# A change to a kernel

A Trainium2 kernel in raw Bass. Each change is traced through the code before it is run; then its result is given, and at the end why.

## The inputs

From the reference program:

~~~python
D_MODEL = 1024
BATCH = 1
SEQ = 256
DEPTH = 2
HEAD_DIM = 64
CHUNK = 64
Q_BLOCK = 128
N_HEADS_A = 8
N_HEADS_B = 8
N_HEADS_C = 8
N_HEADS_D = 8
N_KV_D = 2
LEFT_CHUNKS_C = 8
REL_CLIP = 128
WINDOW_D = 128
WINDOW_CHUNKS_D = WINDOW_D // CHUNK
D_FF = 2816
D_PLE = 256
EPS = 1e-6
NEG = -1e30
A_W = N_HEADS_A * HEAD_DIM
B_W = N_HEADS_B * HEAD_DIM
C_W = N_HEADS_C * HEAD_DIM
D_W = N_HEADS_D * HEAD_DIM
KV_W = N_KV_D * HEAD_DIM
MIX_EVEN = A_W + B_W
MIX_ODD = C_W + D_W
IN_EVEN = 3 * A_W + N_HEADS_A + 3 * B_W
IN_ODD = 3 * C_W + D_W + 2 * KV_W
kernel_name = 'hybrid_streaming_fox_sb_chunk_swa'
_drawn_inputs = setup_inputs
def setup_inputs(seed: int = 0) -> dict:
    key = jax.random.key(seed)
    ks = jax.random.split(key, 24)
    f32 = jnp.float32
    ne = (DEPTH + 1) // 2
    no = DEPTH // 2
    def w(k, shape, fan_in):
        return jax.random.normal(k, shape, f32) * fan_in ** -0.5
    def gain(k, shape):
        return 1.0 + 0.01 * jax.random.normal(k, shape, f32)
    return {
        'x': jax.random.normal(ks[0], (BATCH, SEQ, D_MODEL), f32),
        'p': jax.random.normal(ks[1], (DEPTH, BATCH, SEQ, D_PLE), f32),
        'ln_ffn1': gain(ks[2], (DEPTH, D_MODEL)),
        'w_ffn1_gu': w(ks[3], (DEPTH, D_MODEL, 2 * D_FF), D_MODEL),
        'w_ffn1_down': w(ks[4], (DEPTH, D_FF, D_MODEL), D_FF),
        'ln_mix': gain(ks[5], (DEPTH, D_MODEL)),
        'w_in_even': w(ks[6], (ne, D_MODEL, IN_EVEN), D_MODEL),
        'b_forget': 1.0 + 5.0 * jax.random.uniform(ks[7], (ne, N_HEADS_A), f32),
        'w_out_even': w(ks[8], (ne, MIX_EVEN, D_MODEL), MIX_EVEN),
        'w_in_odd': w(ks[9], (no, D_MODEL, IN_ODD), D_MODEL),
        'rel_bias': 0.1 * jax.random.normal(ks[10], (no, N_HEADS_C, 2 * REL_CLIP + 1), f32),
        'sinks': 0.5 * jax.random.normal(ks[11], (no, N_HEADS_D), f32),
        'w_out_odd': w(ks[12], (no, MIX_ODD, D_MODEL), MIX_ODD),
        'ln_ffn2': gain(ks[13], (DEPTH, D_MODEL)),
        'w_ffn2_gu': w(ks[14], (DEPTH, D_MODEL, 2 * D_FF), D_MODEL),
        'w_ffn2_down': w(ks[15], (DEPTH, D_FF, D_MODEL), D_FF),
        'ln_ple': gain(ks[16], (DEPTH, D_MODEL)),
        'w_ple_gate': w(ks[17], (DEPTH, D_MODEL, D_MODEL), D_MODEL),
        'w_ple_proj': w(ks[18], (DEPTH, D_PLE, D_MODEL), D_PLE),
        'ln_final': gain(ks[19], (D_MODEL,)),
    }
def setup_inputs(seed=0):
    import zlib
    import numpy as np
    out = dict(_drawn_inputs(seed))
    spreads = {}
    factors = {'ln_ffn1': 8.0,
     'ln_mix': 8.0,
     'rel_bias': 31.774,
     'sinks': 7.806,
     'ln_ffn2': 8.0,
     'ln_ple': 64.0,
     'ln_final': 32.215}
    for name, (base, spread) in spreads.items():
        noise = np.random.default_rng([zlib.crc32(name.encode()), seed]).standard_normal(out[name].shape)
        drawn = base * np.exp(spread * noise) if base else spread * noise
        out[name] = __import__('jax').numpy.asarray(drawn.astype(out[name].dtype))
    for name, factor in factors.items():
        out[name] = (out[name] * factor).astype(out[name].dtype)
    return out
~~~

## The kernel

This version passes the check below. Parts that the changes do not touch are left out, as marked.

~~~python
from contextlib import ExitStack
import concourse.bass as bass
from concourse import mybir
ALU = mybir.AluOpType
ACT = mybir.ActivationFunctionType
AX_X = mybir.AxisListType.X
F32 = mybir.dt.float32
F32R = mybir.dt.float32r
BF16 = mybir.dt.bfloat16
I32 = mybir.dt.int32
P = 128
D_MODEL, SEQ, D_FF, D_PLE, DEPTH = 1024, 256, 2816, 256, 2
HD = 64
HEADS = 8
# ... lines 15 to 17 left out
KD = D_MODEL // P
KF = D_FF // P
KPLE = D_PLE // P
TOK = SEQ // P
EPS = 1e-6
BIG = 1e30
RING = 4
CH = KD * 256
CH_DOWN = (KF // 2) * P
LOGITS = 3 * P
MAGIC = 0x5F3759DF
NO_SIGN = 0x7FFFFFFF
SCALE = HD ** -0.5
class Phase:
    def __init__(self, kind, layer, which, c0, chunks, units):
        self.kind, self.layer, self.which, self.c0, self.chunks = kind, layer, which, c0, chunks
        self.unit = units
def plan():
    phases, c = [], 0
    for layer in range(DEPTH):
        for kind, which, chunks, unit in (
            ("gu", 0, 2 * KF // 2, CH // 2), ("down", 0, 2 * KD, CH_DOWN // 2),
            ("in", 0, 12 if layer == 0 else 9, CH // 2), ("out", 0, 4, CH // 2),
            ("gu", 1, 2 * KF // 2, CH // 2), ("down", 1, 2 * KD, CH_DOWN // 2),
            ("proj", 0, 1, CH // 2), ("gate", 0, 4, CH // 2),
        ):
# ... lines 44 to 46 left out
def in_tiles(layer):
    tiles = []
    chunk = 0
    for group in range(2):
        neg = not (layer == 0 and group == 1)
        scale = -SCALE if neg else SCALE
        if layer == 1 and group == 1:
            tiles.append((chunk, 0, "k", 4, 1.0))
            for t in range(TOK):
                tiles.append((chunk, P, "vd", t, 1.0))
            chunk += 1
            for j in range(2):
                for n in range(2):
                    tiles.append((chunk, n * P, "q", 4 + 2 * j + n, scale))
                chunk += 1
            break
        for what in "qkv":
            for j in range(2):
                for n in range(2):
                    if what == "v":
                        tiles.append((chunk, 0, "v", (group, j, n), 1.0))
                    else:
# ... lines 69 to 74 stand in the diff
        if ph.kind == "down":
            ends += [T + r // 2 + 1 for r in range(ph.chunks)]
            T += KD
        elif ph.kind == "in":
            tiles = in_tiles(ph.layer)
# ... lines 80 to 87 stand in the diff
    return ends
def trunk(nc, x, p, ln_ffn1, w_ffn1_gu, w_ffn1_down, ln_mix, w_in_even, b_forget, w_out_even, w_in_odd,
          rel_bias, sinks, w_out_odd, ln_ffn2, w_ffn2_gu, w_ffn2_down, ln_ple, w_ple_gate, w_ple_proj,
          ln_final, out):
    phases, n_chunks = plan()
    n_ffn = 0
    for ph in phases:
        if ph.kind == "gu":
# ... lines 96 to 101 left out
    with ExitStack() as ctx:
        def sb(name, shape, dt):
            return ctx.enter_context(nc.sbuf_tensor(name, shape, dt))
        def sem(name):
            return ctx.enter_context(nc.semaphore(name))
        xT = sb("xT", [P, KD, SEQ], F32)
# ... lines 108 to 110 left out
        with ExitStack() as region:
            osp = region.enter_context(nc.sbuf_tensor("osp", [P, KD, 2, SEQ], F32R))
            qT = region.enter_context(nc.sbuf_tensor("qT", [P, 8, SEQ], F32))
            kT = region.enter_context(nc.sbuf_tensor("kT", [P, 8, SEQ], F32))
            vN = region.enter_context(nc.sbuf_tensor("vN", [P, TOK, 2 * GROUP_W], F32))
            onat = region.enter_context(nc.sbuf_tensor("onat", [P, 2, TOK, P], F32))
        with ExitStack() as region:
            hankel = region.enter_context(nc.sbuf_tensor("hankel", [P, HEADS, 257], F32))
        with ExitStack() as region:
            xin = region.enter_context(nc.sbuf_tensor("xin", [P, TOK, D_MODEL], F32))
            gin = region.enter_context(nc.sbuf_tensor("gin", [P, P], F32))
            proj = region.enter_context(nc.sbuf_tensor("proj", [P, KD, SEQ], F32))
            yT = region.enter_context(nc.sbuf_tensor("yT", [P, KD, SEQ], F32))
            yN = region.enter_context(nc.sbuf_tensor("yN", [P, TOK, D_MODEL], F32))
            rel_sb = region.enter_context(nc.sbuf_tensor("rel_sb", [HEADS, 3 * P], F32))
        hff = sb("hff", [P, KF, 2, SEQ], F32R)
        with ExitStack() as region:
# ... lines 128 to 133 stand in the diff
        probsT = sb("probsT", [P, 2, LOGITS], F32)
        bias_swa = sb("bias_swa", [P, 2, LOGITS], F32)
        mask_causal = sb("mask_causal", [P, LOGITS], F32)
# ... lines 137 to 146 left out
        silu = sb("silu", [P, SEQ], F32)
        hidden = sb("hidden", [P, SEQ], F32)
        tile_b = sb("tile_b", [P, 2, SEQ], F32)
        tile_s = sb("tile_s", [P, SEQ], F32)
        sq = sb("sq", [P, 2, SEQ], F32)
        sqsum = sb("sqsum", [P, SEQ], F32)
        rstd = sb("rstd", [P, SEQ], F32)
        rdiag = sb("rdiag", [P, TOK, P], F32)
        var = sb("var", [P, 2], F32)
        nhalf = sb("nhalf", [P, 2], F32)
        rcol = sb("rcol", [P, 2], F32)
        rtmp = sb("rtmp", [P, 2], F32)
# ... lines 159 to 170 left out
        ps = ctx.enter_context(nc.psum_tensor("ps", [P, 8, 512], F32))
        BANK_OT, BANK_S, BANK_PT, BANK_O = 3, 4, 6, 7
        BANK_COL, BANK_ROW = 7, 6
# ... lines 174 to 176 left out
        tile_done = sem("tile_done")
        in_x, in_g, in_p, in_small = sem("in_x"), sem("in_g"), sem("in_p"), sem("in_small")
        in_rel, rel_out, rel_back, rel_ext = sem("in_rel"), sem("rel_out"), sem("rel_back"), sem("rel_ext")
        consts = sem("consts")
        dist_abs, dist_done = sem("dist_abs"), sem("dist_done")
        gains_t, gains_ready = sem("gains_t"), sem("gains_ready")
        gu_b, gu_sum, gu_norm = sem("gu_b"), sem("gu_sum"), sem("gu_norm")
        gu_silu, gu_prod, gu_hi, gu_lo = sem("gu_silu"), sem("gu_prod"), sem("gu_hi"), sem("gu_lo")
        tb_ready, ts_ready = sem("tb_ready"), sem("ts_ready")
        resid, xs_hi, xs_lo = sem("resid"), sem("xs_hi"), sem("xs_lo")
        sq_ready, sq_added = sem("sq_ready"), sem("sq_added")
        col_done, row_done = sem("col_done"), sem("row_done")
        nstep, rcol_ready, rdiag_ready, rstd_ready = sem("nstep"), sem("rcol_ready"), sem("rdiag_ready"), sem("rstd_ready")
        qkv_ready = sem("qkv_ready")
        wf_hi, wf_lo, fl_done, f_step, f_act = sem("wf_hi"), sem("wf_lo"), sem("fl_done"), sem("f_step"), sem("f_act")
        fcum_done, fk_done, bias_ready = sem("fcum_done"), sem("fk_done"), sem("bias_ready")
        f_biased = sem("f_biased")
        chunk_bias = sem("chunk_bias")
        swa_bias = sem("swa_bias")
        k_swapped = sem("k_swapped")
        scores_done, logits_ready = sem("scores_done"), sem("logits_ready")
        exp_done, pt_done, pt_ready = sem("exp_done"), sem("pt_done"), sem("pt_ready")
        sb_abs, sb_e, sb_log, sb_sp, incl_done, sb_a = sem("sb_abs"), sem("sb_e"), sem("sb_log"), sem("sb_sp"), sem("incl_done"), sem("sb_a")
        pv_done, o_step, o_ready = sem("pv_done"), sem("o_step"), sem("o_ready")
# ... lines 201 to 207 stand in the diff
            return 4 * (f // 2 % 2) + f % 2
        def gain(norm, m):
            col = (norm % 4) * DEPTH * KD + (norm // 4) * KD + m if norm < 4 * DEPTH else 4 * DEPTH * KD + m
            return gains[:, col:col + 1]
        def stream(norm):
            return xsB if norm == 4 else xsA
# ... lines 214 to 217 left out
        def head_q(g):
            _, group, h = heads[g]
            r = HD * (h % 2)
            return slice(r, r + HD), 4 * group + h // 2
# ... lines 222 to 226 left out
        def head_v(g):
            layer, group, h = heads[g]
# ... lines 229 to 234 stand in the diff
            at = [n for n, (_, _, what, idx, _) in enumerate(IN_TILES[layer]) if want(what, idx)]
            return len(IN_TILES[0]) * layer + max(at) + 1
        def weight_source(ph, r):
            i = ph.layer
            if ph.kind == "gu":
# ... lines 240 to 242 left out
            if ph.kind == "down":
                w = (w_ffn1_down, w_ffn2_down)[ph.which]
                m, half = r
# ... lines 246 to 260 left out
        def _(sp):
            def load(ph, r, c, lap=0):
# ... lines 263 to 265 left out
                dst = raw[:, c % RING, 0:k * n].rearrange("p (k n) -> p k n", k=k)
                sp.dma_start(dst, weight_source(ph, r)).then_inc(landed[c % RING], 16)
            x_rows = x[0].rearrange("(t p) d -> p t d", p=P)
            for t in range(TOK):
                sp.dma_start(xin[:, t, :], x_rows[:, t, :]).then_inc(in_x, 16)
            for n, g in enumerate((ln_ffn1, ln_mix, ln_ffn2, ln_ple)):
                rows = DEPTH * KD
                sp.dma_start(gin[n * rows:(n + 1) * rows, :], g.rearrange("l (k p) -> (l k) p", p=P)).then_inc(in_g, 16)
            sp.dma_start(gin[4 * DEPTH * KD:(4 * DEPTH + 1) * KD, :], ln_final.rearrange("(k p) -> k p", p=P)).then_inc(in_g, 16)
            for ph in phases:
                c0 = ph.c0
                if ph.kind == "gu":
                    for r in range(RING):
                        load(ph, (r // 2, r % 2), c0 + r)
                    with sp.Fori(0, (ph.chunks - RING - 2) // RING) as i:
                        for r in range(RING):
                            load(ph, (2 * i + (r + RING) // 2, r % 2), c0 + RING + r, lap=i)
                    for r in range(ph.chunks - 2, ph.chunks):
                        load(ph, (r // 2, r % 2), c0 + r)
                elif ph.kind == "down":
                    with sp.Fori(0, ph.chunks // RING) as i:
                        for r in range(RING):
                            load(ph, (2 * i + r // 2, r % 2), c0 + r, lap=i)
                else:
# ... lines 290 to 299 stand in the diff
            def const(ins):
                made[0] += 1
# ... lines 302 to 366 left out
        def _(act):
# ... lines 368 to 379 left out
            def advance(to):
                while ptr[0] < min(to, 2 * n_chunks):
                    split_unit(ptr[0], phase_of(ptr[0]))
                    ptr[0] += 1
# ... lines 384 to 394 left out
            def gate_up(ph):
                T0, F0, c0 = state["T"], ph.F0, ph.c0
# ... lines 397 to 417 left out
                state["bank"] = 0
            def second_half(bank, n=SEQ):
                T, E = state["T"], state["E"]
                act.wait_ge(tile_done, T + 1)
                if E >= 2:
                    act.wait_ge(ts_ready, E - 1)
                act.activation(tile_b[:, E % 2, 0:n], ps[:, bank, n:2 * n], ACT.Copy).then_inc(tb_ready, 1)
                state["T"] += 1
                state["E"] += 1
# ... lines 427 to 450 stand in the diff
            act.dma_start(rel_scratch.ap(), rel_sb[:]).then_inc(rel_out, 16)
            advance(2 * RING)
            def down(ph, norm):
# ... lines 454 to 460 stand in the diff
                    src = bass.AP(rel_scratch, 0, [[1, P], [3 * P, HEADS], [1, 257]])
# ... lines 462 to 468 stand in the diff
                    else:
                        advance(2 * (c + RING))
                    last = chunk
                    if ph.layer == 1 and what == "k" and idx == 4:
# ... lines 473 to 475 left out
                    if ph.layer == 0 and n == 0:
                        nc.scalar.preload_act_table_set("natural_log_exp_and_others")
                        act.wait_ge(f_step, 4)
                        act.activation(fa[:], fa[:], ACT.Exp, scale=-1.0).then_inc(f_act, 1)
                        act.wait_ge(f_act, 1)
                        act.activation(fa[:], fa[:], ACT.Ln, bias=1.0).then_inc(f_act, 1)
            def attention(layer):
                first = 2 * HEADS * layer
                n = 2 * HEADS
                for i in range(n + 3):
                    g = first + i
                    if i < n:
                        s, b = g % 2, soft_no[g]
                        if not is_sb[g]:
                            for t in range(TOK):
                                act.wait_ge(logits_ready, 2 * b + t + 1)
                                sl = slice(0, P) if t == 0 else slice(P, LOGITS)
                                act.activation(probs[:, s, sl], probs[:, s, sl], ACT.Exp, bias=negmax[:, s, t:t + 1],
                                               scale=-1.0, accum_out=rowsum[:, g % 4, t:t + 1]).then_inc(exp_done, 1)
# ... lines 495 to 499 left out
                        else:
                            k = stick_no[g]
                            act.wait_ge(sb_abs, k + 1)
                            act.activation(probs[:, s], probs[:, s], ACT.Exp, scale=-1.0).then_inc(sb_e, 1)
# ... lines 504 to 511 left out
                    if 3 <= i and (g - 3) % 2 == 1:
                        pair = (g - 3) // 2
                        act.wait_ge(ot_done, pair + 1)
                        act.activation(osp[:, pair % KD, 0, :], ps[:, BANK_OT, 0:SEQ], ACT.Copy).then_inc(os_hi, 1)
            def mixer_out(ph, norm):
                act.wait_ge(o_ready, 2 * HEADS * (ph.layer + 1))
                act.dma_start(pin[:], p[ph.layer, 0].rearrange("(t p) d -> p t d", p=P)).then_inc(in_p, 16)
                for m in range(KD):
                    second_half(m % 4)
                    advance(2 * (ph.c0 + m // 2 + RING) + m % 2)
# ... lines 522 to 538 stand in the diff
                    gate_up(ph)
                elif ph.kind == "down":
                    down(ph, norm)
                    norm += 1
                elif ph.kind == "in":
                    mixer_in(ph)
                    attention(ph.layer)
                elif ph.kind == "out":
# ... lines 547 to 554 stand in the diff
            def split_unit(u, ph, lap=0):
                c, half = u // 2, u % 2
                s, n = c % RING, ph.unit
                sl = slice(half * n, (half + 1) * n)
                dve.wait_ge(hi, u + 1 + 2 * RING * lap)
                dve.tensor_tensor(wsp[:, s, 1, sl], raw[:, s, sl], wsp[:, s, 0, sl].bitcast(F32), ALU.subtract).then_inc(lo, 1)
            def phase_of(u):
                return [ph for ph in phases if ph.c0 <= u // 2][-1]
            def advance(to):
                while ptr[0] < min(to, 2 * n_chunks):
                    split_unit(ptr[0], phase_of(ptr[0]))
                    ptr[0] += 1
            state = {"T": 0, "E": 0, "n": 0, "o": 0}
            def hidden_step(F, b, f, units):
                dve.wait_ge(gu_b, F + 1)
                dve.tensor_tensor(gate_n[:], ps[:, b:b + 3:2, 0:SEQ], tile_b[:], ALU.add).then_inc(gu_sum, 1)
                dve.wait_ge(gu_sum, F + GU_START + 1)
                dve.tensor_tensor(gate_n[:], gate_n[:], rstd[:].unsqueeze(1).broadcast_to([P, 2, SEQ]), ALU.mult).then_inc(gu_norm, 1)
# ... lines 573 to 601 left out
            def add_halves(bank, dst=None, n=SEQ):
                T, E = state["T"], state["E"]
                dve.wait_ge(tb_ready, E + 1)
                if dst is None and n_qkv[0]:
                    dve.wait_ge(qkv_ready, n_qkv[0])
                dve.tensor_tensor(tile_s[:, 0:n] if dst is None else dst, ps[:, bank, 0:n], tile_b[:, E % 2, 0:n],
                                  ALU.add).then_inc(ts_ready, 1)
                state["T"] += 1
                state["E"] += 1
                dve.wait_ge(ts_ready, E + 1)
            def low_part(norm, m):
                R = KD * norm + m
                if norm == 8:
                    return
                dve.wait_ge(xs_hi, R + 1)
                xs = stream(norm)
                dve.wait_ge(resid, R + 1)
                dve.scalar_tensor_tensor(xs[:, m, 1, :], xT[:, m], gain(norm, m), xs[:, m, 0, :].bitcast(F32),
                                         ALU.mult, ALU.subtract).then_inc(xs_lo, 1)
            def inverse_root(norm):
                def step(ins):
                    state["n"] += 1
                    ins.then_inc(nstep, 1)
                    dve.wait_ge(nstep, state["n"])
                dve.wait_ge(col_done, norm + 1)
                step(dve.tensor_scalar(var[:], ps[:, BANK_COL, 0:TOK], 1.0 / D_MODEL, EPS, ALU.mult, ALU.add))
# ... lines 628 to 637 stand in the diff
                    dve.tensor_scalar(rdiag[:, t], ident[:], rcol[:, t:t + 1], None, ALU.mult).then_inc(rdiag_ready, 1)
                dve.wait_ge(row_done, norm + 1)
# ... lines 640 to 646 stand in the diff
            dve.tensor_copy(gains[:], ps[:, 6, 0:(4 * DEPTH + 1) * KD]).then_inc(gains_ready, 1)
            dve.wait_ge(gains_ready, 1)
# ... lines 649 to 655 stand in the diff
            dve.wait_ge(wf_hi, 1)
# ... lines 657 to 663 stand in the diff
                    dve.scalar_tensor_tensor(xT[:, m], tile_s[:], 0.5, xT[:, m], ALU.mult, ALU.add).then_inc(resid, 1)
# ... lines 665 to 671 stand in the diff
                dve.tensor_copy(fa[:], fp[:, :, 1, :]).then_inc(f_step, 1)
                dve.wait_ge(f_step, 2)
                for t in range(TOK):
                    last = dve.tensor_tensor(fl[:, t], fp[:, t, 0, :], fa[:, t], ALU.add)
                last.then_inc(f_step, 1)
                dve.wait_ge(f_step, 3)
                for t in range(TOK):
                    last = dve.scalar_tensor_tensor(fl[:, t], fl[:, t], rcol[:, t:t + 1], bf[:], ALU.mult, ALU.add)
                last.then_inc(f_biased, 1)
                dve.wait_ge(f_biased, 1)
                dve.tensor_scalar(fa[:].bitcast(I32), fl[:].bitcast(I32), NO_SIGN, None, ALU.bitwise_and).then_inc(f_step, 1)
                dve.wait_ge(f_act, 2)
                dve.scalar_tensor_tensor(logf[:], fl[:], 0.0, fa[:], ALU.min, ALU.subtract).then_inc(f_step, 1)
            def mixer_in(ph, norm):
                last = None
                base = len(IN_TILES[0]) * ph.layer
# ... lines 688 to 696 stand in the diff
                        dst = (qT if what == "q" else kT)[:, idx, :]
                        dve.scalar_tensor_tensor(dst, tile_s[:], scale, rstd[:], ALU.mult, ALU.mult).then_inc(qkv_ready, 1)
                    elif what == "v":
                        group, j, t = idx
                        dve.tensor_scalar(vN[:, t, GROUP_W * group + 256 * j:GROUP_W * group + 256 * (j + 1)], tile_s[:],
                                          rcol[:, t:t + 1], None, ALU.mult).then_inc(qkv_ready, 1)
                    else:
                        dve.tensor_scalar(vN[:, idx, GROUP_W:GROUP_W + P], tile_s[:, 0:P], rcol[:, idx:idx + 1], None,
                                          ALU.mult).then_inc(qkv_ready, 1)
                    n_qkv[0] += 1
# ... lines 707 to 712 stand in the diff
                        dve.wait_ge(f_step, 6)
                    if ph.layer == 0 and 4 <= n < 4 + HEADS:
# ... lines 715 to 717 left out
                        dve.scalar_tensor_tensor(bias[:, h, 0:P], fk[:, 0:P], fcum[:, 0, h:h + 1], mask_causal[:, 0:P],
                                                 ALU.subtract, ALU.add)
                        dve.scalar_tensor_tensor(bias[:, h, P:], fk, fcum[:, 1, h:h + 1], mask_causal[:, P:],
                                                 ALU.subtract, ALU.add).then_inc(bias_ready, 1)
            def attention(layer):
# ... lines 723 to 726 left out
                for i in range(n + 3):
                    g = first + i
                    s = g % 2
                    if i < n:
                        _, group, h = heads[g]
                        dve.wait_ge(scores_done, g + 1)
                        S = ps[:, BANK_S + s, 0:LOGITS]
# ... lines 734 to 757 left out
                    if 2 <= i <= n + 1:
                        q = g - 2
                        _, group, h = heads[q]
                        O = ps[:, BANK_O, 0:TOK * HD].rearrange("p (t d) -> p t d", t=TOK)
# ... lines 762 to 768 left out
                        else:
                            def step(ins):
                                state["o"] += 1
                                ins.then_inc(o_step, 1)
                                dve.wait_ge(o_step, state["o"])
# ... lines 774 to 781 left out
                            for t in range(TOK):
                                last = dve.tensor_scalar(dst[:, t], O[:, t], rinv[:, slot, t:t + 1], None, ALU.mult)
                            last.then_inc(o_ready, 1)
                    if i < n and is_sb[g]:
                        dve.wait_ge(sb_log, stick_no[g] + 1)
                        dve.scalar_tensor_tensor(probs[:, s], S, 0.0, probs[:, s], ALU.max, ALU.add).then_inc(sb_sp, 1)
# ... lines 788 to 792 left out
            def mixer_out(ph, norm):
                for m in range(KD):
                    add_halves(m % 4)
                    dve.tensor_tensor(xT[:, m], tile_s[:], xT[:, m], ALU.add).then_inc(resid, 1)
                    advance(2 * (ph.c0 + m // 2 + RING) + m % 2)
                    low_part(norm, m)
# ... lines 799 to 819 stand in the diff
                    inverse_root(norm - 1)
                    gate_up(ph)
                elif ph.kind == "down":
                    down(ph, norm)
                    norm += 1
                elif ph.kind == "in":
                    mixer_in(ph, norm - 1)
                    attention(ph.layer)
                elif ph.kind == "out":
# ... lines 829 to 843 stand in the diff
            reader = {}
            def reuse(bank):
                if bank in reader:
                    pe.wait_ge(*reader[bank])
            def product(bank, weights, moving, first, last, ready=None):
                whi, wlo = weights
                if ready is not None:
                    pe.wait_ge(*ready)
                if last:
                    pe.matmul(ps[:, bank, 0:SEQ], wlo, moving[:, 0, :], start=False, stop=False, skip_group_check=True)
                mm = pe.matmul(ps[:, bank, :], whi, moving[:], start=first, stop=last)
                if not last:
                    pe.matmul(ps[:, bank, 0:SEQ], wlo, moving[:, 0, :], start=False, stop=False, skip_group_check=True)
                return mm
            def chunk_w(slot, k, col, width=256):
                base = k * width + col
                return wsp[:, slot, 0, base:base + P], wsp[:, slot, 1, base:base + P]
            def tile8(bank, slot, col, xs, xs_base=None, sem_=None):
                for k in range(KD):
                    ready = (sem_, xs_base + k + 1) if xs_base is not None else None
                    mm = product(bank, chunk_w(slot, k, col), xs[:, k], k == 0, k == KD - 1, ready)
                mm.then_inc(tile_done, 1)
                return mm
            def column_sums(norm):
                pe.wait_ge(sq_added, KD * (norm + 1))
                if norm == 2:
                    pe.wait_ge(o_ready, 2 * HEADS)
                if norm == 6:
                    pe.wait_ge(o_ready, 4 * HEADS)
                for t in range(TOK):
                    mm = pe.matmul(ps[:, BANK_COL, t:t + 1], sqsum[:, t * P:(t + 1) * P], cumtri[:, 2 * P - 1:2 * P],
                                   start=True, stop=True)
                mm.then_inc(col_done, 1)
# ... lines 877 to 883 left out
            def chunk_ready(c, lap=0):
                pe.wait_ge(lo, 2 * c + 2 + 2 * RING * lap)
# ... lines 886 to 911 left out
            def done_tile(bank):
                state["E"] += 1
                reader[bank] = (ts_ready, state["E"])
# ... lines 915 to 937 left out
            def token_tile(bank, n, t, xs, weights):
                for k in range(KD):
# ... lines 940 to 943 left out
                    mm = pe.matmul(bank[:, 0:2 * n], xs[:, k, 0, t * P:(t + 1) * P], w, start=k == 0, stop=k == KD - 1)
# ... lines 945 to 948 left out
            def forget_logits(xs):
                pe.wait_ge(wf_lo, 1)
                for t in range(TOK):
                    mm = token_tile(ps[:, BANK_O, 2 * HEADS * t:2 * HEADS * (t + 1)], HEADS, t, xs, lambda k: wf[:, :, k, :])
                mm.then_inc(fl_done, 1)
# ... lines 954 to 964 left out
                pe.matmul(ps[:, bank, 0:SEQ], logf[:, 0, h:h + 1].broadcast_to([P, P]), cumtri[:], start=False, stop=True,
                          skip_group_check=True).then_inc(fk_done, 1)
# ... lines 967 to 973 stand in the diff
                        tile8(bank, c % RING, col, xs, KD * norm if n == 0 else None, xs_lo)
                    else:
                        t, w = (idx[2], 256) if what == "v" else (idx, P)
                        view = wsp[:, c % RING, :, 0:KD * 256].rearrange("p s (k n) -> p s k n", k=KD)
                        token_tile(ps[:, bank, :], w, t, xs, lambda k: view[:, :, k, col:col + w]).then_inc(tile_done, 1)
# ... lines 979 to 984 stand in the diff
                    if ph.layer == 0 and n == 3:
                        forget_sums()
# ... lines 987 to 991 left out
            def scores(g):
                layer, group, h = heads[g]
                s, (rows, qt), kt = g % 2, head_q(g), head_k(g)
                S = ps[:, BANK_S + s]
# ... lines 996 to 1000 left out
                if not is_sb[g]:
                    for t, sl, keys in ((0, slice(0, P), P), (1, slice(P, LOGITS), SEQ)):
                        mm = pe.matmul(S[:, sl], qT[rows, qt, t * P:(t + 1) * P], kT[rows, kt, 0:keys], start=True, stop=True)
                else:
# ... lines 1005 to 1007 left out
                    mm = pe.matmul(S[:, 2 * P:LOGITS], kT[rows, kt, P:SEQ], qT[rows, qt, P:SEQ], start=False, stop=True,
# ... lines 1009 to 1026 left out
            def values(g):
# ... lines 1028 to 1035 left out
                O = ps[:, BANK_O]
# ... lines 1037 to 1069 left out
            def mixer_out(ph):
                for m in range(KD):
                    bank, c = m % 4, ph.c0 + m // 2
                    chunk_ready(c)
                    reuse(bank)
                    tile8(bank, c % RING, (m % 2) * P, osp, KD * ph.layer if m == 0 else None, os_lo)
                    done_tile(bank)
                    if m == 5:
                        pe.wait_ge(in_p, 16 * (ph.layer + 1))
                        for k in range(KPLE):
                            for t in range(TOK):
# ... lines 1081 to 1105 stand in the diff
            pe.transpose(ps[:, 6, 0:G], gin[0:G, :], ident[0:G, 0:G]).then_inc(gains_t, 1)
            pe.wait_ge(in_x, 16 * TOK)
            for m in range(KD):
                if m >= 4:
                    pe.wait_ge(resid, m - 3)
                for t in range(TOK):
                    mm = pe.transpose(ps[:, m % 4, t * P:(t + 1) * P], xin[:, t, m * P:(m + 1) * P], ident[:])
                mm.then_inc(tile_done, 1)
                reader[m % 4] = (resid, m + 1)
            norm = 0
            for n, ph in enumerate(phases):
# ... lines 1117 to 1121 left out
                elif ph.kind == "in":
                    mixer_in(ph, norm)
                    attention(ph.layer, norm)
                elif ph.kind == "out":
                    mixer_out(ph)
                    norm += 1
# ... lines 1128 to 1143 stand in the diff
def kernel(**inputs):
    import numpy as _np
# ... lines 1146 to 1150 left out
    for name in _INS:
        a = _np.ascontiguousarray(inputs[name])
        arrays[f"in_{name}_dram"] = a
        args.append(nc.dram_tensor(f"in_{name}_dram", a.shape, _mybir.dt.from_np(a.dtype), kind="ExternalInput").ap())
    args.append(nc.dram_tensor("out_0_dram", (1, SEQ, D_MODEL), _mybir.dt.float32, kind="ExternalOutput").ap())
# ... lines 1156 to 1158 left out
~~~

## The check

Each version is built for the chip and then run in the instruction-level simulator with its race detector on. The run must end, and the outputs must be finite and agree with the reference within bounds. A version can fail by a data race, a semaphore race, a deadlock, NaN or inf, wrong values, a read of memory that it has not written, or a refusal by the build. The simulator fills memory that was never written with NaN and refuses most reads of bytes that still belong to an earlier tile.

## Change 1, to the kernel above

~~~diff
--- before.py
+++ after.py
@@ -69,6 +69,10 @@
                         tiles.append((chunk, n * P, what, 4 * group + 2 * j + n, scale if what == "q" else 1.0))
                 chunk += 1
     return tiles
+PLE_TILES = [("p", 0), ("p", 1), ("g", 0), ("p", 2), ("p", 3), ("g", 1), ("g", 2), ("p", 4), ("p", 5), ("g", 3),
+             ("p", 6), ("p", 7), ("g", 4), ("g", 5), ("g", 6), ("g", 7)]
+def ple_bank(kind, m):
+    return m % 4 if kind == "g" else 4 + m % 2
 def chunk_ends(phases):
     ends, T = [], KD
     for ph in phases:
@@ -80,8 +84,10 @@
             ends += [T + sum(t[0] <= r for t in tiles) for r in range(ph.chunks)]
             T += len(tiles)
         elif ph.kind == "proj":
-            ends.append(T + KD)
-            T += KD
+            ends.append(T + PLE_TILES.index(("p", KD - 1)) + 1)
+        elif ph.kind == "gate":
+            ends += [T + PLE_TILES.index(("g", 2 * r + 1)) + 1 for r in range(ph.chunks)]
+            T += len(PLE_TILES)
         else:
             ends += [T + 2 * r + 2 for r in range(ph.chunks)]
             T += 2 * ph.chunks
@@ -128,6 +134,7 @@
             xsB = region.enter_context(nc.sbuf_tensor("xsB", [P, KD, 2, SEQ], F32R))
         with ExitStack() as region:
             pin = region.enter_context(nc.sbuf_tensor("pin", [P, TOK, D_PLE], F32))
+            region.enter_context(nc.sbuf_tensor("pin_pad", [P, 6 * 2 * SEQ - TOK * D_PLE], F32))
             psp = region.enter_context(nc.sbuf_tensor("psp", [P, KPLE, 2, SEQ], F32R))
         bias = sb("bias", [P, HEADS, LOGITS], F32)
         probs = sb("probs", [P, 2, LOGITS], F32)
@@ -201,7 +208,7 @@
         ot_done, os_hi, os_lo = sem("ot_done"), sem("os_hi"), sem("os_lo")
         p_t, p_hi, p_lo = sem("p_t"), sem("p_hi"), sem("p_lo")
         proj_ready, g_norm, g_sig, g_prod = sem("proj_ready"), sem("g_norm"), sem("g_sig"), sem("g_prod")
-        y_ready, y_out, stored = sem("y_ready"), sem("y_out"), sem("stored")
+        y_ready, y_turned, y_low, y_high, stored = sem("y_ready"), sem("y_turned"), sem("y_low"), sem("y_high"), sem("stored")
         N_CONSTS = 21
         GU_START = 2
         def gu_bank(f):
@@ -229,6 +236,7 @@
             return GROUP_W * group + HD * (h // 4 if layer == 1 and group == 1 else h)
         IN_TILES = [in_tiles(layer) for layer in range(DEPTH)]
         FIRST_SLOT = (12, 8)
+        PLE_UNITS = {"p": (1, 1, 1, 0, 0, 0, 0, 1), "g": (0, 1, 0, 0, 1, 2, 2, 0)}
         def in_bank(n):
             return n % 4 if n < 8 else (n - 8) % 3
         def qkv_count(layer, want):
@@ -290,10 +298,12 @@
                     for r in range(ph.chunks):
                         load(ph, r, c0 + r)
             out_rows = out[0].rearrange("(t p) d -> p t d", p=P)
-            for t in range(TOK):
-                sp.wait_ge(y_out, 2 * (t + 1))
-                sp.dma_start(out_rows[:, t, :], yN[:, t, :]).then_inc(stored, 16)
-            sp.wait_ge(stored, 16 * TOK)
+            for half, written in enumerate((y_low, y_high)):
+                for t in range(TOK):
+                    sp.wait_ge(written, t + 1)
+                    sl = slice(512 * half, 512 * (half + 1))
+                    sp.dma_start(out_rows[:, t, sl], yN[:, t, sl]).then_inc(stored, 16)
+            sp.wait_ge(stored, 2 * 16 * TOK)
         @block.gpsimd
         def _(pool):
             made = [0]
@@ -427,24 +437,25 @@
             def new_stream(norm, m):
                 R = KD * norm + m
                 act.wait_ge(resid, R + 1)
-                if norm == 8:
-                    act.activation(yT[:, m], xT[:, m], ACT.Copy, scale=gain(norm, m)).then_inc(y_ready, 1)
-                else:
+                if norm < 8:
                     act.activation(stream(norm)[:, m, 0, :], xT[:, m], ACT.Copy, scale=gain(norm, m)).then_inc(xs_hi, 1)
                 if R >= 2:
                     act.wait_ge(sq_added, R - 1)
                 act.activation(sq[:, R % 2], xT[:, m], ACT.Square).then_inc(sq_ready, 1)
+                if norm == 8:
+                    act.activation(yT[:, m], xT[:, m], ACT.Copy, scale=gain(norm, m)).then_inc(y_ready, 1)
             for t in range(1):
                 act.dma_start(wf_raw[:], w_in_even[0].rearrange("(k p) n -> p k n", p=P)[:, :, 3 * GROUP_W:3 * GROUP_W + HEADS]).then_inc(in_small, 16)
                 act.dma_start(bf[:], b_forget.broadcast_to([P, HEADS])).then_inc(in_small, 16)
                 act.dma_start(nsink[:], sinks.broadcast_to([P, HEADS])).then_inc(in_small, 16)
                 act.wait_ge(consts, N_CONSTS)
                 act.dma_start(rel_sb[:, 0:2 * REL_CLIP + 1], rel_bias[0]).then_inc(in_rel, 16)
-            advance(4)
             state["T"] += KD
             act.wait_ge(gains_ready, 1)
             for m in range(KD):
                 new_stream(0, m)
+                if m >= KD - 4:
+                    advance(m + 5 - KD)
             act.wait_ge(in_small, 48)
             act.activation(wf[:, 0], wf_raw[:], ACT.Copy).then_inc(wf_hi, 1)
             act.wait_ge(rel_ext, 1)
@@ -454,7 +465,8 @@
                 for m in range(KD):
                     second_half(m % 2)
                     new_stream(norm, m)
-                    advance(2 * (ph.c0 + 2 * m + 6))
+                    if m < KD - 1:
+                        advance(2 * (ph.c0 + 2 * m + 6))
             def mixer_in(ph):
                 if ph.layer == 1:
                     act.wait_ge(tile_done, state["T"])
@@ -462,7 +474,7 @@
                     act.dma_start(hankel[:], src).then_inc(rel_back, 16)
                 last = None
                 for n, (chunk, col, what, idx, scale) in enumerate(IN_TILES[ph.layer]):
-                    second_half(n % 3, P if what == "vd" else SEQ)
+                    second_half(in_bank(n), P if what == "vd" else SEQ)
                     c = ph.c0 + chunk
                     if chunk == last:
                         advance(2 * (c + RING) + 1)
@@ -522,17 +534,18 @@
                     new_stream(norm, m)
                 act.wait_ge(p_t, ph.layer + 1)
                 act.activation(psp[:, :, 0, :], ps[:, 5, :].rearrange("p (k t) -> p k t", k=KPLE), ACT.Copy).then_inc(p_hi, 1)
-            def ple(ph_proj, ph_gate, norm):
+            def ple(ph_proj, norm):
                 layer = ph_proj.layer
-                for m in range(KD):
-                    second_half(m % 4)
-                advance(2 * (ph_proj.c0 + RING + 1))
-                for m in range(KD):
-                    second_half(m % 4)
-                    advance(2 * (ph_gate.c0 + m // 2 + RING) + m % 2)
-                    act.wait_ge(g_norm, KD * layer + m + 1)
-                    act.activation(silu[:], tile_s[:], ACT.Sigmoid).then_inc(g_sig, 1)
-                    new_stream(norm, m)
+                advance(2 * (ph_proj.c0 + 2))
+                for kind, m in PLE_TILES:
+                    second_half(ple_bank(kind, m))
+                    if kind == "g":
+                        act.wait_ge(g_norm, KD * layer + m + 1)
+                        act.activation(silu[:], tile_s[:], ACT.Sigmoid).then_inc(g_sig, 1)
+                        if m:
+                            new_stream(norm, m - 1)
+                    advance(ptr[0] + PLE_UNITS[kind][m])
+                new_stream(norm, KD - 1)
             norm = 1
             for n, ph in enumerate(phases):
                 if ph.kind == "gu":
@@ -547,8 +560,12 @@
                     mixer_out(ph, norm)
                     norm += 1
                 elif ph.kind == "proj":
-                    ple(ph, phases[n + 1], norm)
+                    ple(ph, norm)
                     norm += 1
+            act.wait_ge(rcol_ready, 9)
+            for t in range(TOK):
+                act.wait_ge(y_turned, TOK + t + 1)
+                act.activation(yN[:, t, 512:1024], ps[:, t, :], ACT.Copy, scale=rcol[:, t:t + 1]).then_inc(y_high, 1)
         @block.vector
         def _(dve):
             ptr = [0]
@@ -628,10 +645,15 @@
                 step(dve.tensor_scalar(rcol[:].bitcast(I32), var[:].bitcast(I32), 1, None, ALU.logical_shift_right))
                 step(dve.tensor_scalar(rcol[:].bitcast(I32), rcol[:].bitcast(I32), -1.0, float(MAGIC), ALU.mult, ALU.add))
                 step(dve.tensor_scalar(nhalf[:], var[:], -0.5, None, ALU.mult))
-                for _ in range(3):
+                for _ in range(2):
                     step(dve.tensor_tensor(rtmp[:], rcol[:], rcol[:], ALU.mult))
                     step(dve.tensor_tensor(rtmp[:], rtmp[:], nhalf[:], ALU.mult))
                     step(dve.scalar_tensor_tensor(rcol[:], rtmp[:], 1.5, rcol[:], ALU.add, ALU.mult))
+                step(dve.tensor_tensor(rtmp[:], rcol[:], rcol[:], ALU.mult))
+                step(dve.tensor_tensor(rtmp[:], rtmp[:], nhalf[:], ALU.mult))
+                last = dve.scalar_tensor_tensor(rcol[:], rtmp[:], 1.5, rcol[:], ALU.add, ALU.mult)
+                last.then_inc(rcol_ready, 1)
+                dve.wait_ge(rcol_ready, norm + 1)
                 if norm == 8:
                     return
                 for t in range(TOK):
@@ -640,7 +662,6 @@
                 dve.tensor_scalar(rstd[:], ps[:, BANK_ROW, 0:SEQ], -1.0, None, ALU.mult).then_inc(rstd_ready, 1)
                 dve.wait_ge(rstd_ready, norm + 1)
             dve.memset(rtmp[:], 0.0).then_inc(gu_sum, GU_START)
-            advance(1)
             dve.wait_ge(consts, N_CONSTS)
             dve.tensor_scalar(dist_swa[:].bitcast(I32), dist_swa[:].bitcast(I32), NO_SIGN, None, ALU.bitwise_and).then_inc(dist_abs, 1)
             dve.wait_ge(gains_t, 1)
@@ -649,7 +670,12 @@
             for m in range(KD):
                 dve.wait_ge(tile_done, m + 1)
                 dve.tensor_copy(xT[:, m], ps[:, m % 4, 0:SEQ]).then_inc(resid, 1)
-                low_part(0, m)
+                if m:
+                    low_part(0, m - 1)
+                if m >= KD - 2:
+                    advance(m + 3 - KD)
+            low_part(0, KD - 1)
+            advance(4)
             state["T"] = KD
             dve.wait_ge(in_small, 48)
             dve.tensor_scalar(nsink[:], nsink[:], -1.0, None, ALU.mult).then_inc(f_step, 1)
@@ -657,7 +683,6 @@
             dve.tensor_tensor(wf[:, 1], wf_raw[:], wf[:, 0].bitcast(F32), ALU.subtract).then_inc(wf_lo, 1)
             dve.wait_ge(in_rel, 16)
             dve.tensor_copy(rel_sb[:, 257:], rel_sb[:, 256:257].broadcast_to([HEADS, 3 * P - 257])).then_inc(rel_ext, 1)
-            advance(2 * RING)
             def down(ph, norm):
                 for m in range(KD):
                     add_halves(m % 2)
@@ -665,7 +690,8 @@
                     if m < KD - 1:
                         advance(ptr[0] + 1)
                     low_part(norm, m)
-                    advance(2 * (ph.c0 + 2 * m + 6))
+                    if m < KD - 1:
+                        advance(2 * (ph.c0 + 2 * m + 6))
             def forget_gate():
                 fp = ps[:, BANK_O, 0:TOK * 2 * HEADS].rearrange("p (t s h) -> p t s h", t=TOK, s=2)
                 dve.wait_ge(fl_done, 1)
@@ -688,9 +714,7 @@
                 for n, (chunk, col, what, idx, scale) in enumerate(IN_TILES[ph.layer]):
                     if n == 0:
                         inverse_root(norm)
-                        if ph.layer == 0:
-                            forget_gate()
-                    bank = n % 3
+                    bank = in_bank(n)
                     w = P if what == "vd" else SEQ
                     add_halves(bank, n=w)
                     if what in "qk":
@@ -707,6 +731,8 @@
                     c = ph.c0 + chunk
                     advance(2 * (c + RING) + (chunk == last))
                     last = chunk
+                    if ph.layer == 0 and n == 0:
+                        forget_gate()
                     if ph.layer == 0 and n == 3:
                         dve.wait_ge(fcum_done, 1)
                         dve.tensor_copy(fcum[:], ps[:, BANK_O, 0:TOK * HEADS].rearrange("p (t h) -> p t h", t=TOK)).then_inc(f_step, 1)
@@ -799,21 +825,25 @@
                 dve.wait_ge(p_hi, ph.layer + 1)
                 dve.tensor_tensor(psp[:, :, 1, :], ps[:, 5, :].rearrange("p (k t) -> p k t", k=KPLE),
                                   psp[:, :, 0, :].bitcast(F32), ALU.subtract).then_inc(p_lo, 1)
-            def ple(ph_proj, ph_gate, norm):
+            def ple(ph_proj, norm):
                 layer = ph_proj.layer
-                for m in range(KD):
-                    add_halves(m % 4, dst=proj[:, m])
-                advance(2 * (ph_proj.c0 + RING + 1))
-                inverse_root(norm - 1)
-                for m in range(KD):
-                    add_halves(m % 4)
-                    dve.tensor_tensor(tile_s[:], tile_s[:], rstd[:], ALU.mult).then_inc(g_norm, 1)
-                    advance(2 * (ph_gate.c0 + m // 2 + RING) + m % 2)
-                    dve.wait_ge(g_sig, KD * layer + m + 1)
-                    dve.tensor_tensor(silu[:], silu[:], proj[:, m], ALU.mult).then_inc(g_prod, 1)
-                    dve.wait_ge(g_prod, KD * layer + m + 1)
-                    dve.tensor_tensor(xT[:, m], xT[:, m], silu[:], ALU.add).then_inc(resid, 1)
-                    low_part(norm, m)
+                advance(2 * (ph_proj.c0 + 2))
+                for kind, m in PLE_TILES:
+                    if (kind, m) == ("g", 0):
+                        inverse_root(norm - 1)
+                    if kind == "p":
+                        add_halves(ple_bank(kind, m), dst=proj[:, m])
+                    else:
+                        add_halves(ple_bank(kind, m))
+                        dve.tensor_tensor(tile_s[:], tile_s[:], rstd[:], ALU.mult).then_inc(g_norm, 1)
+                        if m:
+                            low_part(norm, m - 1)
+                        dve.wait_ge(g_sig, KD * layer + m + 1)
+                        dve.tensor_tensor(silu[:], silu[:], proj[:, m], ALU.mult).then_inc(g_prod, 1)
+                        dve.wait_ge(g_prod, KD * layer + m + 1)
+                        dve.tensor_tensor(xT[:, m], xT[:, m], silu[:], ALU.add).then_inc(resid, 1)
+                    advance(ptr[0] + PLE_UNITS[kind][m])
+                low_part(norm, KD - 1)
             norm = 1
             for n, ph in enumerate(phases):
                 if ph.kind == "gu":
@@ -829,15 +859,12 @@
                     mixer_out(ph, norm)
                     norm += 1
                 elif ph.kind == "proj":
-                    ple(ph, phases[n + 1], norm)
+                    ple(ph, norm)
                     norm += 1
             inverse_root(8)
             for t in range(TOK):
-                for half in range(2):
-                    n = 2 * t + half
-                    dve.wait_ge(tile_done, state["T"] + n + 1)
-                    dve.tensor_scalar(yN[:, t, 512 * half:512 * (half + 1)], ps[:, n, :], rcol[:, t:t + 1], None,
-                                      ALU.mult).then_inc(y_out, 1)
+                dve.wait_ge(y_turned, t + 1)
+                dve.tensor_scalar(yN[:, t, 0:512], ps[:, 4 + t, :], rcol[:, t:t + 1], None, ALU.mult).then_inc(y_low, 1)
         @block.tensor
         def _(pe):
             state = {"E": 0}
@@ -967,7 +994,7 @@
             def mixer_in(ph, norm):
                 xs = stream(norm)
                 for n, (chunk, col, what, idx, scale) in enumerate(IN_TILES[ph.layer]):
-                    bank, c = n % 3, ph.c0 + chunk
+                    bank, c = in_bank(n), ph.c0 + chunk
                     chunk_ready(c)
                     reuse(bank)
                     if what in "qk":
@@ -979,6 +1006,7 @@
                     done_tile(bank)
                     if n == 0:
                         column_sums(norm)
+                    if n == 2:
                         spread_rows(norm)
                         if ph.layer == 0:
                             forget_logits(xs)
@@ -1081,25 +1109,24 @@
                                 mm = pe.transpose(ps[:, 5, k * SEQ + t * P:k * SEQ + (t + 1) * P], pin[:, t, k * P:(k + 1) * P], ident[:])
                         mm.then_inc(p_t, 1)
             def ple(ph_proj, ph_gate, norm):
-                c = ph_proj.c0
-                chunk_ready(c)
-                pe.wait_ge(p_lo, ph_proj.layer + 1)
-                for m in range(KD):
-                    reuse(m % 4)
-                    for k in range(KPLE):
-                        mm = product(m % 4, chunk_w(c % RING, k, m * P, D_MODEL), psp[:, k], k == 0, k == KPLE - 1)
-                    mm.then_inc(tile_done, 1)
-                    done_tile(m % 4)
-                    if m == 5:
+                for kind, m in PLE_TILES:
+                    bank = ple_bank(kind, m)
+                    c = ph_proj.c0 if kind == "p" else ph_gate.c0 + m // 2
+                    chunk_ready(c)
+                    reuse(bank)
+                    if kind == "p":
+                        if m == 0:
+                            pe.wait_ge(p_lo, ph_proj.layer + 1)
+                        for k in range(KPLE):
+                            mm = product(bank, chunk_w(c % RING, k, m * P, D_MODEL), psp[:, k], k == 0, k == KPLE - 1)
+                        mm.then_inc(tile_done, 1)
+                    else:
+                        tile8(bank, c % RING, (m % 2) * P, stream(norm), KD * norm if m == 0 else None, xs_lo)
+                    done_tile(bank)
+                    if (kind, m) == ("g", 0):
                         column_sums(norm)
-                for m in range(KD):
-                    c = ph_gate.c0 + m // 2
-                    chunk_ready(c)
-                    reuse(m % 4)
-                    tile8(m % 4, c % RING, (m % 2) * P, stream(norm), KD * norm if m == 0 else None, xs_lo)
-                    if m == 0:
+                    if (kind, m) == ("g", 2):
                         spread_rows(norm)
-                    done_tile(m % 4)
             pe.wait_ge(consts, N_CONSTS)
             pe.wait_ge(in_g, 16 * 5)
             G = (4 * DEPTH + 1) * KD
@@ -1128,16 +1155,18 @@
                 elif ph.kind == "proj":
                     ple(ph, phases[n + 1], norm)
                     norm += 1
-            column_sums(8)
-            for t in range(TOK):
-                for half in range(2):
-                    bank = 2 * t + half
+            def result(half):
+                for t in range(TOK):
+                    bank = (4, 0)[half] + t
                     reuse(bank)
                     for j in range(4):
                         m = 4 * half + j
                         pe.wait_ge(y_ready, m + 1)
                         mm = pe.transpose(ps[:, bank, j * P:(j + 1) * P], yT[:, m, t * P:(t + 1) * P], ident[:])
-                    mm.then_inc(tile_done, 1)
+                    mm.then_inc(y_turned, 1)
+            result(0)
+            column_sums(8)
+            result(1)
 _INS = ['x', 'p', 'ln_ffn1', 'w_ffn1_gu', 'w_ffn1_down', 'ln_mix', 'w_in_even', 'b_forget', 'w_out_even', 'w_in_odd',
         'rel_bias', 'sinks', 'w_out_odd', 'ln_ffn2', 'w_ffn2_gu', 'w_ffn2_down', 'ln_ple', 'w_ple_gate', 'w_ple_proj',
         'ln_final']
~~~

### Trace

1. Hunks in order.
 - `PLE_TILES`, `ple_bank`: 16 interleaved tiles, p in banks 4/5, g in banks 0..3. `chunk_ends` follows them.
 - `pin_pad` moves `psp` inside the region shared with `xsB`.
 - `y_out` is split into `y_turned`, `y_low`, `y_high`. `PLE_UNITS` is new. The store becomes four DMAs.
 - ACT: `yT` is written after the square; early `advance` calls are spread over the opening; `down` skips the last advance; `in_bank` is used; `ple` is rewritten; a tail makes the upper half of `yN`.
 - DVE: `rcol_ready` on the last Newton step; delayed `low_part`; `advance(2 * RING)` removed; `forget_gate` moved after tile 0; `ple` and tail rewritten.
 - PE: `in_bank`; `spread_rows` and `forget_logits` at n == 2; `ple` interleaved; `result(half)`.

2. `psp` placement. `xsB` is 8*2*256*4 = 16384 bytes. `pin` takes 2048, the pad 2560*4 = 10240, so `psp` starts at 12288 and is 4096 bytes, ending at 16384. It therefore lies on `xsB[:, 6:8]`, and the region does not grow. Does layer 0's `ple` (stream norm 4, `xsB`) overwrite `psp` too early? ACT writes m = 6 with `new_stream(norm, m - 1)` in the g7 step, after `second_half` waited for g7's `tile_done`; p7 is index 11, g7 index 15. TensorE matmuls complete in program order, per the Trainium skill's TensorE page, so every `psp` read is over. DVE's low part follows `xs_hi`. `xsB[:, 0]` lies over `pin`, whose transposes ended in `mixer_out`, before `p_t`. In layer 1, `pin` is loaded after `o_ready`, long after gate-up read `xsB`. Safe.

3. Weight units in `ple`, relative to the proj chunk. `down` at m = 6 advances to `2 * (c0 + 18)`; with 16 down chunks that is two chunks past its end, so the count enters at 4. Then: p0 5, p1 6, g0 6, p2 7, p3 7, g1 8, g2 to p6 8, p7 9, g4 10, g5 12, g6 14, g7 14.
 - Chunk 4 takes chunk 0's slot: unit 8 is split at p7, and `ends` for proj is T + 11 + 1 = T + 12, exactly p7.
 - Chunk 5 (slot of g0/g1) is split at g5, chunk 6 (slot of g2/g3) at g6. Both ends are past.
 - g6 needs units 8 and 9, done by DVE at g4, which needs only PE's g4.
No unit waits for a tile behind it.

4. Can `inverse_root(norm - 1)` before DVE's g0 deadlock? It waits for `row_done`, which PE gives after g2. Before that PE issues p2, p3 (banks 4, 5; readers p0 and p1 already added), g1, g2 (banks 1, 2, free since earlier phases). g2 needs gate chunk 1, units 4 and 5, which DVE split at p0 and p1. ACT splits them after its own p0 and p1, before blocking on `g_norm`. So PE reaches `spread_rows` unaided.

5. Inside a g step: DVE adds, raises `g_norm`, then `low_part(norm, m - 1)` waits for `xs_hi`. ACT after `g_norm` writes `silu`, then runs `new_stream(norm, m - 1)`, whose `resid` was raised at the end of DVE's previous g step. No cycle. Is `silu` rewritten while DVE still reads the old one? The reading add precedes `g_norm`'s instruction on DVE, a strict FIFO queue by the Trainium skill, and DVE has passed waits on later work of its own such as `ts_ready`. `tile_s` is rewritten only after `g_sig`; p tiles go to `proj`. Each `proj[:, m]` precedes its g: g1 after p3, g3 after p5, g4 after p7. Closed.

6. `mixer_in`. DVE blocks in `inverse_root` until PE has done tiles 0, 1, 2. Tiles 0 and 1 use chunk 0, tile 2 chunk 1; both were split by `down` at m = 6. Banks 0..2 carry readers of earlier phases. PE then does `spread_rows` and `forget_logits`; bank 7 was read by DVE before `rdiag_ready`, so the logits do not overwrite live sums. `forget_gate` after tile 0 waits `fl_done`, which does not depend on tile 3. ACT's n == 0 wait for `f_step` 4: nsink 1, copy 2, add 3, mask 4, all after DVE's n = 0 tile, whose advance ACT matched earlier. No cycle.

7. `in_bank`: n = 0..7 gives 0,1,2,3,0,1,2,3, then 0,1,2. All three engines use the same function. Bank 3 at n = 3 is free: the down phase used 0 and 1 after consuming gate-up results. Attention writes bank 3 (`BANK_OT`) after many later tiles. The bank of the forget broadcast (`bank` near line 954) is left out, so a clash with bank 3 at n = 7 cannot be settled.

8. Opening. DVE advances 1 at m = 6 and 2 at m = 7; ACT advanced 1 at m = 4 and 2 at m = 5, whose `resid` 5 and 6 are already given. `low_part(0, 7)` and `advance(4)` need ACT's m = 7, which needs `resid` 8. Satisfied. DVE enters gate-up with two chunks where it had four. Tiles f = 0, 1 use chunks 0 and 1, and f = 2, 3 use banks 6 and 7, the row and column banks, so the norm work belongs before them. Gate-up's own advances are left out; the old entry states (8 units at first, 7 after `out`) already differed, which points to a catch-up there.

9. Gate-up after `ple`: could f = 2 overwrite bank 4 before p6 was read? PE's g6 waits for unit 9, which DVE splits after the p7 add. Ordered.

10. Tail. `rcol_ready` counts one per `inverse_root`, norms 0 to 8: 9 at the end, as ACT waits. `result(0)` writes banks 4, 5 after `reuse` (p6, p7) and raises `y_turned` to 1, 2; `result(1)` writes banks 0, 1 after g4, g5 and raises 3, 4. DVE waits t + 1 and reads banks 4 + t; ACT waits 3, 4 and reads banks t. The two write disjoint halves of `yN`. `column_sums(8)` in bank 7 does not wait on a later reader. `stored` reaches 4 * 16 = 64 = `2 * 16 * TOK`. The PSUM reads by ACT and DVE are legal and come after PE's writes of those banks, by the `y_turned` waits.

11. Numerics: three Newton steps remain, and sums merely move in time.

12. Forecast: no fault is met on the printed lines. The riskiest new access is `xsB[:, 6]` over `psp`, closed by ACT's g7 `second_half` wait. Residual risk lies in the unprinted gate-up prologue and forget bank. A pass is expected.

Verdict before the run: it passes the check (chance of passing: 85 in 100).

### Result

The version passed the check.

## Why change 1 passed

A near version failed with a data race:

~~~text
RaceCondition: Single-core race (core 0)
WRITE(xsB) without proper synchronization with prior op READ(psp) which is PE instruction #2942, but this WRITE is only synchronized with PE instructions through #2936.
Prior Instruction I-7878 :  PE Matmult out=[dt.float32@ps_set+2560:[[4096, 128], [1, 256]]] in=[dt.float32r@psp_set:[[1024, 128], [1, 256]], dt.float32r@wsp_set+2688:[[16384, 128], [1, 128]]] start_tensor_calc=False stop_tensor_calc=False tile_size=(128, 128) tile_position=(0, 0) 
[cut]
~~~

From that version to this one:

~~~diff
--- before.py
+++ after.py
@@ -135,4 +135,5 @@
         with ExitStack() as region:
             pin = region.enter_context(nc.sbuf_tensor("pin", [P, TOK, D_PLE], F32))
+            region.enter_context(nc.sbuf_tensor("pin_pad", [P, 6 * 2 * SEQ - TOK * D_PLE], F32))
             psp = region.enter_context(nc.sbuf_tensor("psp", [P, KPLE, 2, SEQ], F32R))
         bias = sb("bias", [P, HEADS, LOGITS], F32)
@@ -236,5 +237,5 @@
         IN_TILES = [in_tiles(layer) for layer in range(DEPTH)]
         FIRST_SLOT = (12, 8)
-        PLE_UNITS = {"p": (1, 1, 1, 0, 0, 0, 0, 1), "g": (0, 1, 0, 0, 1, 1, 2, 0)}
+        PLE_UNITS = {"p": (1, 1, 1, 0, 0, 0, 0, 1), "g": (0, 1, 0, 0, 1, 2, 2, 0)}
         def in_bank(n):
             return n % 4 if n < 8 else (n - 8) % 3
~~~

The place closest to breaking is `psp`, which shares bytes with `xsB`. In layer 0 the interleaved tiles write the new `xsB` stream while later `p` tiles still read `psp`.

One `xsB[:, k]` is 2 * 256 * 4 = 2048 bytes, and `pin` is also 2048. Without `pin_pad`, `psp[:, 0]` lies exactly on `xsB[:, 1]`. ACT writes that slice in its g2 step, through `new_stream(norm, m - 1)`, with PE ordered through g2 (index 6) and, by way of DVE's `row_done` wait, the `spread_rows` after it, but through no later tile. Tiles p4 and p5 (7 and 8) still read `psp`.

The near run names this: a WRITE(xsB) unordered with PE's READ(psp). The named matmul has bank offset 2560 = 5 * 512. Its weight offset 2688 = 2048 + 640 is slot 0, low part, column 5 * 128. It is therefore p5, k = 0. The writer is not printed; it is likely ACT's g2 write.

`pin_pad` (2560 floats, 10240 bytes) moves `psp` to bytes 12288 to 16384, over `xsB[:, 6:8]`. ACT first writes there in its g7 step (index 15), after `act.wait_ge(tile_done, T + 1)`. PE's last `psp` reader is p7 (index 11).

The deciding rule, from the message, is that a write must be ordered after earlier reads of the same bytes.

On a chip. No chip run of this version is shown, and a pass in the simulator leaves that open.

The trace in hindsight. Step 2 decided it: it placed `psp` on `xsB[:, 6:8]` and closed the overwrite with ACT's g7 wait, after p7.

Step 6 is false in "all after DVE's n = 0 tile": the first `f_step` increment, on `nsink`, stands in the opening, and only the other three follow tile 0. The conclusion is unaffected.

Left-out lines carried step 6 (the body of `spread_rows`), step 7 (the forget broadcast's bank) and step 8 (gate-up's advances, a guessed catch-up). In the simulator the pass settles the bank 3 doubt at n = 7 and DVE's smaller entry count into gate-up.

To carry over. When a change interleaves two phases whose buffers alias, compute which slice of one lies on which bytes of the other, and compare the last reader's tile with the first writer's wait.
